# Hybrid transformer block: gated linear attention, convolution mixer and feed-forward

A Trainium2 kernel in Tile, and a series of changes to it. Each change is traced through the code, then its result is given.

The kernel runs one block over 2048 tokens of width 1024, in four blocks of 512 tokens taken two at a time as a half. Weight units are multiplied on TensorE by the seven products of `PRODUCTS`, with operands split into hi and lo float32r parts. `gate` forms the low-rank product `a` and the gate inputs `z`, `forget_gate` turns them into decays, and the attention then runs in chunks of 128 tokens with a carried state. SBUF tiles come from tagged pools with a fixed number of slots, and results pass between phases through DRAM scratch. Order follows from the tile accesses, with `placed` and `issue_after` adding order on an engine's queue and `tick` stepping the generators in `background` between products.

## The inputs

The reference program's inputs, by name, type and shape:

~~~text
x: float32 [1, 2048, 1024]
norm1_g: float32 [1, 1024]
w_in: float32 [1, 1024, 3088]
w_gate_up: float32 [1, 16, 256]
b_gate: float32 [1, 256]
gla_norm_g: float32 [1, 128]
conv_w: float32 [1, 3, 512]
w_out: float32 [1, 1024, 1024]
norm2_g: float32 [1, 1024]
w_ffn_gate: float32 [1, 1024, 2816]
w_ffn_up: float32 [1, 1024, 2816]
w_ffn_down: float32 [1, 2816, 1024]
norm_f_g: float32 [1024]
~~~

## The kernel

This version passes the check below. Parts that the changes do not touch are left out, as marked.

~~~python
from contextlib import ExitStack
from collections import deque
from itertools import chain
import concourse.bass as bass
import concourse.tile as tile
from concourse import mybir
from concourse._compat import with_exitstack
from concourse.masks import make_identity
F32 = mybir.dt.float32
F32R = mybir.dt.float32r
U32 = mybir.dt.uint32
AF = mybir.ActivationFunctionType
ALU = mybir.AluOpType
PSUM = bass.MemoryType.PSUM
DRAM = bass.MemoryType.DRAM
P = 128
D = 1024
SEQ = 2048
PB = 512
NB = SEQ // PB
KD = D // P
PT = PB // P
HEADS = 4
DFF = 2816
NF = DFF // P
GROUPS = (0, 2, 5, 8)
LAST_GROUP = GROUPS[-1]
EARLY = 7
EPS = 1e-6
PRODUCTS = [
    ("A11", "B11"), ("S1", "T1"), ("S2", "T2"), ("A12", "B21"),
    ("S3", "T3"), ("S4", "B22"), ("A22", "T4"),
]
LATER = ("B21", "T3", "B22", "T4")
WHOLE = ("T3", "B22", "T4")
C_G1, C_G2, C_GF, C_BG, C_GN, C_CW = 0, 8, 16, 24, 26, 27
N_SMALL = 39
@with_exitstack
def tile_hymba_block(ctx, tc, x, xt, win, wa, wgu, wout, wffn, wdown, wdown_first, small, out):
    nc = tc.nc
    act, dve, pool, pe = nc.scalar, nc.vector, nc.gpsimd, nc.tensor
    def pool_of(name, bufs, **kw):
        return ctx.enter_context(tc.tile_pool(name=name, bufs=bufs, **kw))
# ... lines 44 to 52 left out
    mixer = mixing.enter_context(tc.tile_pool(name="mixer", bufs=1))
    mtiny = mixing.enter_context(tc.tile_pool(name="mtiny", bufs=2))
    bx = [mixing.enter_context(tc.tile_pool(name="bx", bufs=11)), None]
    ident = mixer.tile([P, P], F32, name="ident")
    make_identity(nc, ident)
    ones = const.tile([P, P], F32, name="ones")
    dve.memset(ones[:], 1.0)
    mask = mixer.tile([P, 2, P], F32, name="mask")
    dve.memset(mask[:], 1.0)
    pool.affine_select(
        out=mask[:], in_=mask[:], compare_op=ALU.is_ge, fill=0.0, base=0,
        pattern=[[0, 2], [1, P]], channel_multiplier=-1,
    )
    one_t = ones[:, 0:1]
    eps = const.tile([P, 1], F32, name="eps")
    dve.memset(eps[:], EPS)
    sml = const.tile([P, N_SMALL], F32, name="sml")
    nc.sync.dma_start(sml[:], small)
    wz = mixer.tile([P, 2, 256], F32R, name="wz")
    wa_sb = mixer.tile([P, 23 * 32], F32R, name="wa_sb")
    dve.memset(wa_sb[:].bitcast(F32), 0.0)
    scores = mixer.tile([P, HEADS, P], F32, name="scores")
    dve.memset(scores[:], 0.0)
    carry = mixer.tile([P, HEADS, P], F32, name="carry")
    dve.memset(carry[:], 0.0)
    state = [mixer.tile([P, P], F32, name=f"state{i}") for i in range(2)]
    halo = mixer.tile([P, 4, 2], F32, name="halo")
    dve.memset(halo[:], 0.0)
    def scratch(name, n):
        return [
            [dram.tile([P, PB], F32, name=f"{name}{b}_{i}") for i in range(n)] for b in range(NB)
        ]
    s_kq, s_d, s_v, s_g = scratch("sk", 4), scratch("sd", 2), scratch("sv", 4), scratch("sg", 4)
    s_x1 = scratch("sx", KD)
    s_mix = [[dram.tile([P, 2, PB], F32, name=f"sm{b}_{k}") for k in range(4)] for b in range(NB)]
    s_gla = [dram.tile([P, HEADS, 2, PB], F32, name=f"sgla{b}") for b in range(NB)]
    s_act = [
        [
            {
                n: dram.tile([P, 2, PB], F32, name=f"sa{half}_{m}_{n}")
                for n in ("B11", "B12", "B21", "B22", "T1", "T2", "T3", "T4")
            }
            for m in range(NF // 2)
# ... lines 96 to 98 left out
    s_h2 = {n: [dram.tile([P, PB], F32, name=f"sf{n}_{k}") for k in range(4)] for n in LATER}
    def made_ahead(name, whole):
        return dram.tile([P, PB] if whole else [P, 2, PB], F32, name=name)
    s_h2p = {
        n: [made_ahead(f"sh{n}_{k}", True) for k in range(4)] for _, n in PRODUCTS
    }
    s_h1 = {
        n: [made_ahead(f"si{n}_{k}", n in WHOLE) for k in range(4)] for _, n in PRODUCTS
    }
    def col(c):
        return sml[:, c : c + 1]
    def bank(name="mm"):
        return ps.tile([P, PB], F32, name=name, tag="mm")
    def tt(name):
        return tp.tile([P, PB], F32, name=name, tag="t")
    def bt(name, shape=(P, PB)):
        return bx[0].tile(list(shape), F32, name=name, tag="b")
    def load(dst, src):
        return nc.sync.dma_start(dst, src)
    def store(dst, src):
        return nc.sync.dma_start(dst, src)
    last_hi, raw_loads = [], []
    strict, queue = [], {}
    def placed(engine, make):
        with ExitStack() as stack:
            if strict and engine in queue:
                stack.enter_context(tc.issue_after(queue[engine].ins))
            i = make()
        if strict:
            queue[engine] = i
        return i
    def split(src, hi, lo, rest="dve"):
        last_hi[:] = [placed("act", lambda: act.activation(hi, src, AF.Copy))]
        minus = (dve if rest == "dve" else pool).tensor_tensor
        return placed(rest, lambda: minus(lo, src, hi.bitcast(F32), ALU.subtract))
    def rsqrt(y, v, l, y0):
        placed("act", lambda: act.activation(l, v, AF.Ln))
        placed("act", lambda: act.activation(y0, l, AF.Exp, scale=-0.5))
        newton(y, v, l, y0)
    def newton(y, v, l, y0):
        placed("dve", lambda: dve.tensor_tensor(l, y0, y0, ALU.mult))
        placed("dve", lambda: dve.scalar_tensor_tensor(l, l, -0.5, v, ALU.mult, ALU.mult))
        placed("dve", lambda: dve.scalar_tensor_tensor(y, l, 1.5, y0, ALU.add, ALU.mult))
    def column_rstd(ssq, n, rb=None):
        rb = ssq if rb is None else rb
        tot = bank("tot")
        pe.matmul(tot[:], ones[:], ssq[:], start=True, stop=True)
        finish_rstd(rb, tot, n)
        return rb
    def both_rstd(ssq, rb):
        tot = [bank("tot") for _ in range(2)]
        for j in range(2):
            pe.matmul(tot[j][:], ones[:], ssq[j][:], start=True, stop=True)
        l, y0 = [[bt(n) for _ in range(2)] for n in ("l", "y0")]
        with tc.issue_after(last_silu[0].ins):
            last_exp[:] = [act.preload_act_table_set("natural_log_exp_and_others")]
# ... lines 155 to 167 left out
    def finish_rstd(v, tot, n, rb=None):
        l, y0 = bt("l"), bt("y0")
        act.activation(l[:], tot[:], AF.Ln, bias=eps[:], scale=1.0 / n)
        act.activation(y0[:], l[:], AF.Exp, scale=-0.5)
        dve.tensor_scalar(v[:], tot[:], 1.0 / n, EPS, ALU.mult, ALU.add)
        newton((v if rb is None else rb)[:], v[:], l[:], y0[:])
    background = []
    pace, ahead, hurry = [0], [], []
    def step():
        while background:
            try:
                next(background[0])
                return
            except StopIteration:
                background.pop(0)
    def tick():
        pace[0] += 1
        if pace[0] % 2 == 0 or hurry:
            step()
        elif ahead and pace[0] % 4 == 1:
            next(ahead[0], None)
    def begun(work, n):
        for _ in range(n):
            next(work)
            yield
    def together(*works):
        works = list(works)
        while works:
            works = [w for w in works if next(w, works) is None]
            yield
    def unhurried():
        hurry.clear()
        yield
    def pause(n):
        for _ in range(n):
            yield
    def drain_background(until=lambda: False):
        while background and not until():
            step()
    def split_op(src):
        o = opp.tile([P, 2, PB], F32R, name="op", tag="op")
        split(src, o[:, 0, :], o[:, 1, :])
        return o
    def no_operands():
        return {b: [] for _, b in PRODUCTS}
# ... lines 213 to 215 left out
        def fetch():
            if order:
                k, j = order.pop(0)
                h = bt("h")
                load(h[:], src(k, j))
                ahead.append((k, j, h))
        def quad():
            k, j, h = ahead.popleft()
            fetch()
            with tc.issue_after(last_plus[0].ins):
                scaled(col(g + k), rb[j], h)
            return h
# ... lines 228 to 252 left out
    def build_first(h, raw):
# ... lines 254 to 257 left out
        def turn(n, i, rest="dve"):
            w[n] = weight_quarter(raw[:, i, :], rest)
        def fill(n):
            for _ in range(n):
                q = w["A11"][:, 0, :]
                placed("pe", lambda: pe.matmul(warm[:], q[:, 0:P], q, start=True, stop=True))
# ... lines 264 to 272 left out
        def scale():
            k, j = next(scale_next, (None, None))
            if j is not None:
                placed("dve", lambda: scaled(col(C_G1 + k), rbs[j], h[k, j]))
# ... lines 277 to 281 left out
        for k, j in places:
# ... lines 283 to 285 left out
            x = opp.tile([P, 2, PB], F32R, name="op", tag="op")
# ... lines 287 to 308 left out
        def difference(n, ks, beside=False):
            for k in ks:
                yy, aa, bb = [h[k + dk, j][:] for dk, j in terms[n]]
                if beside:
                    pool.tensor_tensor(yy, aa, bb, ALU.subtract)
                else:
                    placed("dve", lambda: dve.tensor_tensor(yy, aa, bb, ALU.subtract))
        def parts(n, ks):
            for k in ks:
                dk, j = terms[n][0]
                ops[n].append(split_op(h[k + dk, j][:]))
# ... lines 320 to 338 left out
    def weight_quarter(src, rest="dve"):
        n = src.shape[-1]
        if n > PB // 2:
            beside.clear()
            h = wqp.tile([P, 2, PB], F32R, name="wq", tag="wq")[:, :, 0:n]
        elif beside:
            h = beside.pop()
        else:
            both = wqp.tile([P, 2, PB], F32R, name="wq", tag="wq")
# ... lines 348 to 351 left out
    def raw_weights(src):
        n = src.shape[-1]
        raw = rawp.tile([P, 4 * PB], F32, name="raw", tag="raw")[:, 0 : 4 * n]
        raw = raw.rearrange("p (a n) -> p a n", a=4)
        raw_loads.append(load(raw, src))
        return raw
    def unit_weights(w, src, raw=None):
# ... lines 359 to 361 left out
        s1 = rawp.tile([P, PB], F32, name="s1", tag="s1", bufs=1)[:, 0:n]
# ... lines 363 to 373 left out
        w["A22"] = weight_quarter(a22)
    def product_step(o, w, op, k, first, s=slice(0, PB)):
        n = len(op)
        c = slice(k * P, (k + 1) * P)
        wh, wl = w[:, 0, c], w[:, 1, c]
        xh, xl = op[k][:, 0, s], op[k][:, 1, s]
        pe.matmul(o[:, s], wh, xh, start=first and k == 0, stop=False, skip_group_check=True)
        pe.matmul(o[:, s], wh, xl, start=False, stop=False, skip_group_check=True)
        return pe.matmul(o[:, s], wl, xh, start=False, stop=k == n - 1, skip_group_check=True)
    begun_weights, last_plus = [], []
    def begin_weights(src):
        w = {}
        making = unit_weights(w, src)
        next(making)
        begun_weights.append((w, making))
    def unit(src, ops, into=None, raw=None, onto=None):
# ... lines 390 to 396 left out
        def mul(i, o=None):
            first = o is None
            o = bank() if first else o
            n, m = PRODUCTS[i]
            split_whole(late.pop(i, ()))
            for k in range(len(ops[m])):
                product_step(o, w[n], ops[m], k, first)
            tick()
            return o
        def copied(name, o, at):
            if onto is not None:
                return plus(onto[at], o)
            t = tt(name) if into is None else into[at]
            act.activation(t[:], o[:], AF.Copy)
            return t
        def plus(t, o):
            last_plus[:] = [dve.tensor_tensor(t[:], o[:], t[:], ALU.add)]
            return t
# ... lines 415 to 426 left out
        if into or onto:
            copied("c21", oa, (1, 0))
        return [(0, 0, c11, False), (1, 1, c22, False), (0, 1, c12, False), (1, 0, oa, True)]
    def settled(c, in_psum):
        if not in_psum:
            return c
        s = tt("c11")
        act.activation(s[:], c[:], AF.Copy)
        return s
    last_silu, last_exp, late = [], [], {}
    def silu(c, in_psum):
        s = tt("sg") if in_psum else c
        with ExitStack() as stack:
            if last_exp:
                stack.enter_context(tc.issue_after(last_exp[0].ins))
            last_silu[:] = [act.activation(s[:], c[:], AF.Silu)]
        return s
    def row_stats(b):
        ssq = mtiny.tile([P, PT, 2], F32, name="ssq", tag="ssq")
        def fetch(t):
            xs = [bt("xn") for _ in range(2)]
            for e, xn in enumerate(xs):
                r0 = b * PB + t * P
                load(xn[:], x[r0 : r0 + P, e * PB : (e + 1) * PB])
            return xs
        nxt = fetch(0)
        yield
        for t in range(PT):
# ... lines 455 to 457 left out
            for e, xn in enumerate(xs):
                with tc.issue_after(queue["act"].ins):
                    act.activation(xn[:], xn[:], AF.Square, accum_out=ssq[:, t, e : e + 1])
            yield
        dve.tensor_tensor(ssq[:, :, 0], ssq[:, :, 0], ssq[:, :, 1], ALU.add)
        mean_square(ssq)
        rbs[b] = rows_rstd(ssq)
    def mean_square(ssq):
        v = ssq[:, :, 0]
        placed("dve", lambda: dve.tensor_scalar(v, v, 1.0 / D, EPS, ALU.mult, ALU.add))
    def rows_rstd(ssq):
        v = ssq[:, :, 0]
        l, y0 = [mtiny.tile([P, PT], F32, name=n, tag=n) for n in ("rl", "ry")]
        rsqrt(v, v, l[:], y0[:])
        rep = bt("rep", (P, PT, P))
        all4 = v.rearrange("p (t c) -> p t c", c=1).to_broadcast([P, PT, P])
        placed("dve", lambda: dve.tensor_copy(rep[:], all4))
        rb_ps = bank("rb_ps")
        for t in range(PT):
            to = rb_ps[:, t * P : (t + 1) * P]
            placed("pe", lambda: pe.transpose(to, rep[:, t, :], ident[:]))
        return rb_ps
    rbs, raws, last_load, rows, squares = {}, {}, [], {}, {}
    def row_squares(b, t):
        placed("act", lambda: act.activation(
            rows[b, t], rows[b, t], AF.Square, accum_out=squares[b][:, t, 0:1]
        ))
    def first_loads():
        raw = rawp.tile([P, 4, PB], F32, name="raw", tag="raw")
        def load_rows(b, ts):
            if b not in squares:
                squares[b] = mtiny.tile([P, PT, 2], F32, name="ssq", tag="ssq")
            for t in ts:
                xr = opp.tile([P, 2 * PB], F32, name="xr", tag="op")
                rows[b, t] = xr[:]
                r0 = b * PB + t * P
                load(xr[:], x[r0 : r0 + P, :])
        def load_columns(b, ks):
            for k in ks:
                h = raws[k, b] = tt("h") if len(raws) < 6 else bt("h")
                last_load[:] = [load(h[:], xt[b, :, k, :])]
        load_rows(0, range(PT))
        for i in (0, 3, 1, 2):
            raw_loads.append(load(raw[:, i, :], win[0][:, i, :]))
        load_columns(0, range(4))
        for ts, ks in (((0, 1), (4, 5)), ((2,), (6,)), ((3,), (7,))):
            load_rows(1, ts)
            load_columns(0, ks)
        load_columns(1, range(KD))
        return raw
    def scaled(g, rb, h):
        return dve.scalar_tensor_tensor(h[:], h[:], g, rb[:], ALU.mult, ALU.mult)
    def gate_weights():
        raw = bt("wa", (P, KD, 32))
        load(raw[:], wa)
        wgu_sb = bt("wgu_sb", (P, 256))
        for i in range(8):
            load(wgu_sb[16 * i : 16 * i + 16, :], wgu[0:16, :])
        top = wa_sb[:, 0 : 12 * 32].rearrange("p (m f b e c) -> p m f b e c", m=2, f=3, b=2, e=2)
        low = wa_sb[:, 12 * 32 : 20 * 32].rearrange("p (m f b e c) -> p m f b e c", m=2, f=2, b=2, e=2)
        r0, r1 = [
            raw[:, s, 0:16].rearrange("p (m b) c -> p m b c", m=2) for s in (slice(0, 4), slice(4, 8))
        ]
        for m in range(2):
            for f in (1, 2):
                split(r0[:, m], top[:, m, f, :, 0, :], top[:, m, f, :, 1, :])
            split(r1[:, m], low[:, m, 1, :, 0, :], low[:, m, 1, :, 1, :])
        split(wgu_sb[:], wz[:, 0, :], wz[:, 1, :])
        strict.clear()
        yield
    def opening(difference, parts):
        for ks in ((0, 1), (2, 3)):
            difference("T1", ks)
            parts("T1", ks)
            yield
        difference("T3", range(4), True)
        for ks in ((0, 1), (2, 3)):
            difference("T2", ks)
            parts("T2", ks)
            yield
        begin_weights(win[2])
        difference("T4", range(4), True)
        yield
        for ks in ((0, 1), (2, 3)):
            parts("T3", ks)
            yield
        yield
        for k in range(4):
            parts("T4", (k,))
            yield
    def h1_ahead():
        def put(n, k, h):
            if n in WHOLE:
                store(s_h1[n][k][:], h[:])
                return
            hi, lo = [bx[0].tile([P, PB], F32R, name=e, tag="b") for e in ("hi", "lo")]
            split(h[:], hi[:], lo[:])
            for e, y in enumerate((hi, lo)):
                store(s_h1[n][k][:, e, :], y[:].bitcast(F32))
        yield from combine(lambda k, j: xt[2 + j, :, k, :], C_G1, (rbs[2], rbs[3]), put)
    def load_pairs(src):
        ops = no_operands()
        for _, n in PRODUCTS:
            ops[n] = [(load_whole if n in WHOLE else load_pair)(p) for p in src[n]]
        return ops
    def load_whole(src):
        o = opp.tile([P, 2, PB], F32R, name="op", tag="op")
        load(o[:, 1, :].bitcast(F32), src[:])
        split(o[:, 1, :].bitcast(F32), o[:, 0, :], o[:, 1, :])
        return o
    def load_pair(src):
        o = opp.tile([P, 2, PB], F32R, name="op", tag="op")
        load(o[:].bitcast(F32), src[:])
        return o
    def gate(half, ops):
        a = bank("a_ps")
        names = "B11", "T1", "B21", "B22"
        for n in names:
            for k in range(4):
                m, b = divmod(k, 2)
                q = b + {"B11": 6 * m + 2, "T1": 6 * m, "B21": 4 * m + 14, "B22": 4 * m + 12}[n]
                w = wa_sb[:, 32 * q : 32 * q + P]
                for e in range(2):
                    pe.matmul(
                        a[:], w, ops[n][k][:, e, :], start=(n, k, e) == ("B11", 0, 0),
                        stop=n == "B22" and k == 3 and e == 1, skip_group_check=True,
                    )
        a_sb = bx[0].tile([P, PB], F32R, name="a_sb", tag="b")
        act.activation(a_sb[:], a[:], AF.Copy)
        for j in range(2):
            hi, lo = [slice(64 * j + 32 * e, 64 * j + 32 * e + 32) for e in range(2)]
            dve.tensor_tensor(a_sb[lo, :], a[hi, :], a_sb[hi, :].bitcast(F32), ALU.subtract)
        yield
        for j in range(2):
            small = decays[2 * half + j] = [
                mtiny.tile([P, 2, PT], F32, name=n, tag=n, bufs=4) for n in ("em", "dn", "el")
            ]
            for i in range(2):
                z = bank("z")
                for e in range(2):
                    r = slice(64 * j, 64 * j + 64 - 32 * e)
                    w = wz[r, e, i * P : (i + 1) * P]
                    pe.matmul(z[:], w, a_sb[r, :], start=e == 0, stop=e == 1)
                forget_gate(2 * half + j, i, z, *small)
                yield
    def forget_gate(b, i, z, em, dn, el):
        bg = col(C_BG + i)
        t1, t2 = bt("g1"), bt("g2")
        act.activation(t1[:], z[:], AF.Abs, bias=bg)
        dve.tensor_scalar(t2[:], z[:], bg, 0.0, ALU.add, ALU.min)
        act.activation(t1[:], t1[:], AF.Exp, scale=-1.0)
        act.activation(t1[:], t1[:], AF.Ln, bias=one_t)
        dve.tensor_tensor(t2[:], t2[:], t1[:], ALU.subtract)
        for t in range(PT):
            s = slice(t * P, (t + 1) * P)
            dve.tensor_tensor_scan(t1[:, s], ones[:], t2[:, s], 0.0, ALU.mult, ALU.add)
        bs = t1.rearrange("p (a b) -> p a b", b=P)
        dd = t2.rearrange("p (a b) -> p a b", b=P)
        act.activation(em[:, i, :], bs[:, :, 63], AF.Exp, scale=1.0 / 16.0)
        dve.tensor_tensor(dd, bs, bs[:, :, 63:64].to_broadcast([P, PT, P]), ALU.subtract)
        act.activation(el[:, i, :], dd[:, :, P - 1], AF.Exp, scale=1.0 / 16.0)
        dve.tensor_tensor(dn[:, i, :], em[:, i, :], el[:, i, :], ALU.mult)
        store(s_d[b][i][:], t2[:])
    def in_proj(half, ops, first=None, raws=()):
        def units():
            for u in range(12) if half else (0, 1, 2, 3, 6, 7, 8, 4, 5, 9, 10, 11):
                if half or u > 1:
                    us = unit(win[u], ops, raw=raws[u] if u < len(raws) else None)
                else:
                    us = plain_unit(win[u], ops) if u else first
                if half == 0 and u == 1:
                    del ops["B12"]
                yield us
# ... lines 631 to 636 left out
        for i0 in (0, 2):
            if not half and i0:
                hurry.append(True)
                output_gate(half, units)
                hurry.clear()
            cc = {(r, j): settled(c, p) for r, j, c, p in next(units)}
            ch = {(r, j): c for r, j, c, _ in next(units)}
            for r in range(2):
                i = i0 + r
                left = halo[:, i, :]
                for j in range(2):
                    s = tp.tile([P, PB + 2], F32, name="u", tag="t")
# ... lines 649 to 659 left out
            for r, j, c, _ in next(units):
                y = cc[r, j]
                dve.tensor_tensor(y[:], c[:], y[:], ALU.mult)
                hi = tp.tile([P, PB], F32R, name="hi", tag="t")
                split(y[:], hi[:], y[:].bitcast(F32R))
                dst = s_mix[2 * half + j][i0 + r]
                store(dst[:, 0, :], hi[:].bitcast(F32))
                store(dst[:, 1, :], y[:])
    def output_gate(half, units):
        for i0 in (0, 2):
            for r, j, c, p in next(units):
                store(s_g[2 * half + j][i0 + r][:], silu(c, p)[:])
        background.append(gla_half(half))
# ... lines 673 to 695 left out
    def gla_load(b, t):
        s = slice(t * P, (t + 1) * P)
        kq, e, vt, g = [bt(n, (P, 4, P)) for n in ("kq", "ee", "vt", "gt")]
        for dst, src in ((kq, s_kq[b]), (e[:, 2:4, :], s_d[b]), (vt, s_v[b]), (g, s_g[b])):
            for i, r in enumerate(src):
                load(dst[:, i, :], r[:, s])
        act.activation(e[:, 0:2, :], e[:, 2:4, :], AF.Exp, scale=-1.0 / 16.0)
        act.activation(e[:, 2:4, :], e[:, 2:4, :], AF.Exp, scale=1.0 / 16.0)
# ... lines 704 to 708 left out
    def gla_scores(b, t, kq, kt, v, g):
        sc = [ps.tile([P, 2, P], F32, name="sc", tag="mm") for _ in range(2)]
        for i in range(2):
            for e in range(2):
                r = slice(64 * e, 64 * e + 64)
                pe.matmul(sc[e][:, i, :], kq[r, i, :], kq[r, 2 + i, :], start=True, stop=True)
        smv = scores.rearrange("p (i e) c -> p e i c", e=2)
        for e in range(2):
            dve.copy_predicated(smv[:, e], mask[:].bitcast(U32), sc[e][:])
        kt_ps = ps.tile([P, 2, P], F32, name="kt_ps", tag="mm")
        for i in range(2):
            pe.transpose(kt_ps[:, i, :], kq[:, i, :], ident[:])
        v_ps = ps.tile([P, HEADS, P], F32, name="v_ps", tag="mm")
        for h in range(HEADS):
            pe.transpose(v_ps[:, h, :], v[:, h, :], ident[:])
        act.activation(kt[:, 0:2, :], kt_ps[:], AF.Copy)
        act.activation(v[:], v_ps[:], AF.Copy)
        if b or t:
            em = decays[b][0]
            for h in range(HEADS):
                i, r = h // 2, slice(64 * (h % 2), 64 * (h % 2) + 64)
                act.activation(carry[r, h, :], state[i][r, :], AF.Copy, scale=em[r, i, t : t + 1])
        return kq, kt, v, g
    def gla_outputs(b, t, kq, kt, v, g):
        first = b == 0 and t == 0
        _, dn, el = decays[b]
        o = ps.tile([P, HEADS, P], F32, name="o_ps", tag="mm")
        for h in range(HEADS):
            pe.matmul(o[:, h, :], scores[:, h, :], v[:, h, :], start=True, stop=first)
            if not first:
                pe.matmul(o[:, h, :], kq[:, 2 + h // 2, :], carry[:, h, :], start=False, stop=True)
        if b < NB - 1 or t < PT - 1:
            kv = ps.tile([P, 2, P], F32, name="kv", tag="mm")
            for i in range(2):
                for e in range(2):
                    pe.matmul(
                        kv[64 * e : 64 * e + 64, i, :], kt[:, i, 64 * e : 64 * e + 64],
                        v[:, 2 * i + e, :], start=True, stop=True,
                    )
            for i in range(2):
                last = el[:, i, t : t + 1]
                if first:
                    dve.tensor_scalar(state[i][:], kv[:, i, :], last, None, ALU.mult)
                else:
                    kvs = mtiny.tile([P, P], F32, name="kvs", tag="kvs", bufs=1)
                    dve.tensor_scalar(kvs[:], kv[:, i, :], last, None, ALU.mult)
                    dve.scalar_tensor_tensor(
                        state[i][:], state[i][:], dn[:, i, t : t + 1], kvs[:], ALU.mult, ALU.add
                    )
        ssq, l, y0 = [mtiny.tile([P, HEADS], F32, name=n, tag=n) for n in ("hsq", "hl", "hy")]
        osb = bt("osb", (P, HEADS, P))
        for h in range(HEADS):
            act.activation(osb[:, h, :], o[:, h, :], AF.Square, accum_out=ssq[:, h : h + 1])
        dve.tensor_scalar(ssq[:], ssq[:], 1.0 / P, EPS, ALU.mult, ALU.add)
        rsqrt(ssq[:], ssq[:], l[:], y0[:])
        rs = ssq[:].rearrange("p (h c) -> p h c", c=1).to_broadcast([P, HEADS, P])
        dve.tensor_tensor(osb[:], o[:], rs, ALU.mult)
        return osb, g
    def gla_finish(b, t, osb, g):
        ot = ps.tile([P, HEADS, P], F32, name="ot", tag="mm")
        for h in range(HEADS):
            pe.transpose(ot[:, h, :], osb[:, h, :], ident[:])
        dve.scalar_tensor_tensor(osb[:], ot[:], col(C_GN), g[:], ALU.mult, ALU.mult)
        split(osb[:], g[:].bitcast(F32R), osb[:].bitcast(F32R))
        for e, y in enumerate((g, osb)):
            store(s_gla[b][:, :, e, t * P : (t + 1) * P], y[:])
    def plain_weights(src, n):
        raw = rawp.tile([P, 4, PB], F32, name="raw", tag="raw")
        load(raw[:, 0:n, :], src)
        for i in range(n):
            h = weight_quarter(raw[:, i, :])
            for k in range(4):
                yield h[:, 0, k * P : (k + 1) * P], h[:, 1, k * P : (k + 1) * P]
    def sum_squares(ssq, y, first):
        if first:
            act.activation(ssq[:], y, AF.Square)
        else:
            q = tt("q")
            act.activation(q[:], y, AF.Square)
            pool.tensor_tensor(ssq[:], ssq[:], q[:], ALU.add)
    def build_mix(half):
        def pair(b, k):
            return load_pair(s_gla[b][:, k] if k < HEADS else s_mix[b][k - HEADS])
        return [[pair(2 * half + j, k) for j in range(2)] for k in range(KD)]
    def out_proj(half, ops, ahead=None, rest=None):
        ssq = []
        ws = chain.from_iterable(plain_weights(wout[u], 4) for u in range(4))
        for d0 in range(0, KD, 2):
            o = {(e, j): bank() for e in range(2) for j in range(2)}
            for k in range(KD):
                for e in range(2):
                    wh, wl = next(ws)
                    for j in range(2):
                        m = ops[k][j]
                        pe.matmul(o[e, j][:], wh, m[:, 0, :], start=k == 0, stop=False)
                        pe.matmul(o[e, j][:], wh, m[:, 1, :], start=False, stop=False)
                    for j in range(2):
                        pe.matmul(
                            o[e, j][:], wl, ops[k][j][:, 0, :], start=False, stop=k == KD - 1
                        )
                if k == 3:
                    ys = {}
                    for e in range(2):
                        for j in range(2):
                            ys[e, j] = tt("y")
                            load(ys[e, j][:], xt[2 * half + j, :, d0 + e, :])
                if half:
                    for _ in range(1 if d0 == KD - 2 else 2):
                        next(rest if d0 == KD - 2 else ahead, None)
                tick()
            if d0 == 0:
                ssq += [
                    tiny.tile([P, PB], F32, name=f"ssx{j}", tag=f"ssx{j}", bufs=1)
# ... lines 822 to 831 left out
    def h2_first(ssq, ops):
# ... lines 833 to 835 left out
        for j in range(2):
            rb.append(tiny.tile([P, PB], F32, name="rb2", tag="rb"))
            column_rstd(ssq[j], D, rb[j])
            yield
        def put(n, k, h):
            if n in LATER:
                store(s_h2[n][k][:], h[:])
            else:
                ops[n].append(split_op(h[:]))
        yield from combine(lambda k, j: s_x1[j][k][:], C_G2, rb, put)
    def h2_rest(ops):
        hs = deque()
        order = [(n, k) for n in LATER for k in range(4)]
        def fetch():
            if order:
                n, k = order.pop(0)
                h = bt("h")
                load(h[:], s_h2[n][k][:])
                hs.append((n, h))
        for _ in range(4):
# ... lines 856 to 862 left out
    def h2_ahead(ssq):
        for _ in range(3):
            yield
        rb = [bank("rb_ps") for _ in range(2)]
        yield from both_rstd(ssq, rb)
        def put(n, k, h):
            store(s_h2p[n][k][:], h[:])
        yield from combine(lambda k, j: s_x1[2 + j][k][:], C_G2, rb, put)
    def load_h2():
        ops, loads = no_operands(), raw_loads[-1]
        for _, n in PRODUCTS:
            for k in range(4):
                o = opp.tile([P, 2, PB], F32R, name="op", tag="op")
                with tc.issue_after(loads.ins):
                    load(o[:, 1, :].bitcast(F32), s_h2p[n][k][:])
                ops[n].append(o)
        return ops
    def split_whole(ops):
        for o in ops:
            split(o[:, 1, :].bitcast(F32), o[:, 0, :], o[:, 1, :])
    def ffn_up(half, ops, raw=None):
        for m in range(NF // 2):
# ... lines 885 to 900 left out
    def split_later(dst, values):
        for n, y in values:
            store_split(dst[n], y)
            yield
    def store_split(dst, y):
        o = bx[1].tile([P, 2, PB], F32R, name="so", tag="so")
        split(y[:], o[:, 0, :], o[:, 1, :])
        store(dst[:], o[:].bitcast(F32))
    def act_op(half, m, n):
        o = opp.tile([P, 2, PB], F32R, name="op", tag="op")
        load(o[:].bitcast(F32), s_act[half][m][n][:])
        return o
    def ffn_down(half):
        y, early = {}, {}
        raw = raw_weights(wdown_first[0])
        def group_op(m, n):
            return early.pop((m, n)) if (m, n) in early else act_op(half, m, n)
        for u, m0 in enumerate(GROUPS):
# ... lines 919 to 923 left out
            if last and half:
                begun = set()
                ssq = [
                    tiny.tile([P, PB], F32, name=f"ssx{j}", tag=f"ssx{j}", bufs=1) for j in range(2)
                ]
            for d0 in range(0, KD, 2):
# ... lines 930 to 934 left out
                if u == 0:
                    for d in (d0, d0 + 1):
                        if d < KD - 1:
                            pair = opp.tile([P, 2, PB], F32, name="y", tag="op")
# ... lines 939 to 963 left out
    def finish_later(half):
        ssq = [
            tiny.tile([P, PB], F32, name=f"ssx{j}", tag=f"ssx{j}", bufs=1) for j in range(2)
# ... lines 967 to 976 left out
        for j in range(2):
# ... lines 978 to 980 left out
            for d in range(KD):
                y = bt("y")
                load(y[:], s_x1[2 * half + j][d][:])
                yield
                dve.scalar_tensor_tensor(y[:], y[:], col(C_GF + d), rb[j][:], ALU.mult, ALU.mult)
                store(out[2 * half + j, :, d, :], y[:])
    def last_unit(src, ops, b12, y, ssq):
        raw = raw_weights(src)
        w = [weight_quarter(raw[:, i, :]) for i in (0, 1, 3, 2)]
        columns = (ops["B11"], ops["B21"]), (b12, ops["B22"])
        with tc.issue_after(last_hi[0].ins):
            act.preload_act_table_set("natural_log_exp_and_others")
        known = bt("known", (P, P + KD))
        means, gains = known[:, 0:P], known[:, P : P + KD]
        dve.memset(means, 1.0 / D)
        dve.tensor_scalar(gains, sml[:, C_GF : C_GF + KD], -0.5, None, ALU.mult)
        halves = slice(0, PB // 2), slice(PB // 2, PB)
        whole = slice(0, PB)
        queues = {}
        def queued(eng, issue):
            with ExitStack() as stack:
                if eng in queues:
                    stack.enter_context(tc.issue_after(queues[eng].ins))
                queues[eng] = issue()
        def steps(o, r, j, s):
            for i in range(2):
                for k in range(len(b12)):
                    queued(pe, lambda: product_step(o, w[2 * r + i], columns[j][i], k, i == 0, s))
                    yield
        def product(r, j, s):
            o = bank()
            for _ in steps(o, r, j, s):
                pass
            return o
        def residual(o, r, j, s):
            yy = y[KD - 2 + r, j][:, s]
            queued(dve, lambda: dve.tensor_tensor(yy, o[:, s], yy, ALU.add))
            q = tt("q")
            act.activation(q[:, s], yy, AF.Square)
            return q
        def summed(tot, q, s, first=False, last=False):
            queued(pe, lambda: pe.matmul(tot[:, s], means, q[:, s], start=first, stop=last))
        def logs(j, tot, s):
            l, y0 = bt("l"), bt("y0")
            act.activation(l[:, s], tot[:, s], AF.Ln, bias=eps[:])
            act.activation(y0[:, s], l[:, s], AF.Exp, scale=-0.5)
            return l, y0
        def factor(j, tot, s, l, y0):
            rb = bank("rb")
            queued(dve, lambda: dve.tensor_tensor(l[:, s], y0[:, s], y0[:, s], ALU.mult))
            queued(
# ... lines 1032 to 1043 left out
        def scale(ds, j, s, rb):
            for d in ds:
                yy, g = y[d, j][:, s], gains[:, d : d + 1]
                queued(
                    dve,
                    lambda: dve.scalar_tensor_tensor(yy, yy, g, rb[:, s], ALU.mult, ALU.mult),
                )
                store(out[2 + j, :, d, s], yy)
        def scale_beside(ds, j, s):
            for d in ds:
                yy = y[d, j][:, s]
                pool.tensor_tensor(yy, yy, ssq[j][:, s], ALU.mult)
                store(out[2 + j, :, d, s], yy)
# ... lines 1057 to 1061 left out
        sa, sb = halves
        tot = [bank("tot") for _ in range(3)]
        o = product(0, 0, whole)
        q = residual(o, 0, 0, whole)
# ... lines 1066 to 1071 left out
        pool.tensor_tensor(ssq[1][:, sa], ssq[1][:, sa], p[:, sa], ALU.add)
        summed(tot[0], ssq[0], whole, first=True)
        o = bank()
        for n, _ in enumerate(steps(o, 1, 1, sa)):
            if n == 2:
                summed(tot[0], q7, whole, last=True)
        l0 = logs(0, tot[0], whole)
        p7 = residual(o, 1, 1, sa)
        o = product(0, 1, sb)
        summed(tot[1], ssq[1], sa, first=True)
        rb0 = factor(0, tot[0], whole, *l0)
        act.activation(ssq[0][:], rb0[:], AF.Copy)
        scale_beside(range(KD - 1), 0, whole)
        scale((KD - 1,), 0, whole, rb0)
        r = residual(o, 0, 1, sb)
        o = bank()
        for n, _ in enumerate(steps(o, 1, 1, sb)):
            if n == 0:
                summed(tot[1], p7, sa, last=True)
        l1 = logs(1, tot[1], sa)
        summed(tot[2], ssq[1], sb, first=True)
        summed(tot[2], r, sb)
        rb1 = factor(1, tot[1], sa, *l1)
        r7 = residual(o, 1, 1, sb)
        scale((0, 1), 1, sa, rb1)
        summed(tot[2], r7, sb, last=True)
        l2 = logs(1, tot[2], sb)
        scale((2, 3, 4, 5, 6, 7), 1, sa, rb1)
        rb2 = factor(1, tot[2], sb, *l2)
        act.activation(ssq[1][:, sb], rb2[:, sb], AF.Copy)
        scale_beside((0, 1), 1, sb)
        scale((2, 3, 4, 5, 6, 7), 1, sb, rb2)
    act.preload_act_table_set("natural_log_exp_and_others")
    strict.append(True)
    raw = first_loads()
    ops, first, difference, parts = build_first(raws, raw)
    hurry.append(True)
    background.extend(
        [
            opening(difference, parts), gate_weights(), gate(0, ops),
            together(row_stats(2), row_stats(3)), unhurried(), h1_ahead(),
        ]
    )
    in_proj(0, ops, first)
    drain_background(lambda: len(background) < 2)
    raws = [raw_weights(win[u]) for u in range(2)]
    ops = load_pairs(s_h1)
    first_gla = background.pop(0)
    background.extend([begun(first_gla, 10), gate(1, ops), first_gla])
    in_proj(1, ops, raws=raws)
    drain_background(lambda: (1, PT - 1) in done)
    ssq = out_proj(0, build_mix(0))
    drain_background(lambda: (3, PT - 1) in done)
    h2 = no_operands()
# ... lines 1126 to 1128 left out
    bx[:] = [
        ctx.enter_context(tc.tile_pool(name=n, bufs=bufs, reuse_waits="tile"))
# ... lines 1131 to 1140 left out
_INS = ["x", "xt", "win", "wa", "wgu", "wout", "wffn", "wdown", "wdown_first", "small"]
_OUTS = [((NB, P, KD, PB), "float32")]
def _layout(i):
# ... lines 1144 to 1149 left out
    def tiles(m, c0):
        return m[:, c0 : c0 + P].reshape(-1, P, P)
    def unit(m, c0, c1):
        t0, t1 = tiles(m, c0), tiles(m, c1)
        quads = [t0[:4], t0[4:], t1[4:], t1[:4]]
        return np.stack(quads).transpose(2, 0, 1, 3).reshape(P, 4, PB)
# ... lines 1156 to 1159 left out
    wa[:, :, :16] = w[:, a : a + 16].reshape(KD, P, 16).transpose(1, 0, 2)
    wgu = np.zeros((4, 32, 256), w.dtype)
    wgu[:, :16] = np.asarray(i["w_gate_up"])[0]
    wg, wu = np.asarray(i["w_ffn_gate"])[0], np.asarray(i["w_ffn_up"])[0]
    ff = []
    for m in range(NF // 2):
        ff += [unit(s, 2 * m * P, (2 * m + 1) * P) for s in (wg, wu)]
    def stream(m, n, group):
        t = np.stack([tiles(m, d * P) for d in range(KD)])
        t = t.reshape(KD // group, group, -1, P, P).transpose(0, 2, 1, 3, 4).reshape(n, 16, P, P)
        return t.transpose(0, 2, 1, 3).reshape(n, P, 4, PB)
    wd = np.asarray(i["w_ffn_down"])[0]
    def down(m0, n):
        us = []
        for d0 in range(0, KD, 2):
            t0, t1 = [tiles(wd, (d0 + e) * P)[2 * m0 : 2 * (m0 + n)] for e in range(2)]
            us.append(np.stack([t0[0::2], t0[1::2], t1[1::2], t1[0::2]]))
        return np.stack(us).transpose(0, 3, 1, 2, 4).reshape(-1, P, 4, n * P)
# ... lines 1178 to 1187 left out
    return {
# ... lines 1189 to 1191 left out
        "wa": wa,
        "wgu": wgu.reshape(P, 256),
        "wout": c(stream(np.asarray(i["w_out"])[0], 4, 2)),
        "wffn": c(np.stack(ff)),
# ... lines 1196 to 1199 left out
def kernel(**inputs):
# ... lines 1201 to 1208 left out
    for name in _INS:
        a = given[name]
        arrays[f"in_{name}_dram"] = a
        args.append(
            nc.dram_tensor(
# ... lines 1214 to 1216 left out
    for i, (shape, dtype) in enumerate(_OUTS):
        dt = _mybir.dt.from_np(_np.dtype(dtype))
        args.append(nc.dram_tensor(f"out_{i}_dram", shape, dt, kind="ExternalOutput").ap())
    with _tile.TileContext(nc, schedule_with_timeline_sim=True) as tc:
        tile_hymba_block(tc, *args)
    r = _run(nc, [arrays], core_ids=[0])
# ... lines 1223 to 1225 left out
~~~

## The check

Each version is built for the chip and then run in the instruction-level simulator with its race detector on. The run must end, and the outputs must be finite and agree with the reference within bounds. A version can fail by a data race (a PSUM bank conflict among them), a semaphore race, a deadlock, NaN or inf, wrong values, a read of memory that it has not written, or a refusal by the build. The simulator fills memory that was never written with NaN and refuses most reads of bytes that still belong to an earlier tile. Tile gives a tile its slot at its first write; tiles of one tag take their slots in the order in which the code first writes them, while other ready work may be reordered; a deadlock over slots is found when the kernel is built.

## Change 1, to the kernel above

~~~diff
--- before.py
+++ after.py
@@ -68,7 +68,7 @@
     dve.memset(eps[:], EPS)
     sml = const.tile([P, N_SMALL], F32, name="sml")
     nc.sync.dma_start(sml[:], small)
-    wz = mixer.tile([P, 2, 256], F32R, name="wz")
+    wgu_sb = mixer.tile([64, 256], F32, name="wgu_sb")
     wa_sb = mixer.tile([P, 23 * 32], F32R, name="wa_sb")
     dve.memset(wa_sb[:].bitcast(F32), 0.0)
     scores = mixer.tile([P, HEADS, P], F32, name="scores")
@@ -510,19 +510,12 @@
     def gate_weights():
         raw = bt("wa", (P, KD, 32))
         load(raw[:], wa)
-        wgu_sb = bt("wgu_sb", (P, 256))
-        for i in range(8):
-            load(wgu_sb[16 * i : 16 * i + 16, :], wgu[0:16, :])
-        top = wa_sb[:, 0 : 12 * 32].rearrange("p (m f b e c) -> p m f b e c", m=2, f=3, b=2, e=2)
-        low = wa_sb[:, 12 * 32 : 20 * 32].rearrange("p (m f b e c) -> p m f b e c", m=2, f=2, b=2, e=2)
-        r0, r1 = [
-            raw[:, s, 0:16].rearrange("p (m b) c -> p m b c", m=2) for s in (slice(0, 4), slice(4, 8))
-        ]
-        for m in range(2):
-            for f in (1, 2):
-                split(r0[:, m], top[:, m, f, :, 0, :], top[:, m, f, :, 1, :])
-            split(r1[:, m], low[:, m, 1, :, 0, :], low[:, m, 1, :, 1, :])
-        split(wgu_sb[:], wz[:, 0, :], wz[:, 1, :])
+        top = wa_sb[:, 0 : 12 * 32].rearrange("p (k e c) -> p k e c", e=6, c=16)
+        low = wa_sb[:, 12 * 32 : 20 * 32].rearrange("p (k e c) -> p k e c", e=4, c=16)
+        r0, r1 = raw[:, 0:4, 0:16], raw[:, 4:8, 0:16]
+        split(r0, top[:, :, 2, :], top[:, :, 3, :])
+        split(r0, top[:, :, 4, :], top[:, :, 5, :])
+        split(r1, low[:, :, 2, :], low[:, :, 3, :])
         strict.clear()
         yield
     def opening(difference, parts):
@@ -574,30 +567,25 @@
         names = "B11", "T1", "B21", "B22"
         for n in names:
             for k in range(4):
-                m, b = divmod(k, 2)
-                q = b + {"B11": 6 * m + 2, "T1": 6 * m, "B21": 4 * m + 14, "B22": 4 * m + 12}[n]
+                q = {"B11": 3 * k + 1, "T1": 3 * k, "B21": 2 * k + 13, "B22": 2 * k + 12}[n]
                 w = wa_sb[:, 32 * q : 32 * q + P]
                 for e in range(2):
                     pe.matmul(
                         a[:], w, ops[n][k][:, e, :], start=(n, k, e) == ("B11", 0, 0),
                         stop=n == "B22" and k == 3 and e == 1, skip_group_check=True,
                     )
-        a_sb = bx[0].tile([P, PB], F32R, name="a_sb", tag="b")
+        a_sb = bt("a_sb")
         act.activation(a_sb[:], a[:], AF.Copy)
-        for j in range(2):
-            hi, lo = [slice(64 * j + 32 * e, 64 * j + 32 * e + 32) for e in range(2)]
-            dve.tensor_tensor(a_sb[lo, :], a[hi, :], a_sb[hi, :].bitcast(F32), ALU.subtract)
         yield
         for j in range(2):
             small = decays[2 * half + j] = [
                 mtiny.tile([P, 2, PT], F32, name=n, tag=n, bufs=4) for n in ("em", "dn", "el")
             ]
             for i in range(2):
-                z = bank("z")
-                for e in range(2):
-                    r = slice(64 * j, 64 * j + 64 - 32 * e)
-                    w = wz[r, e, i * P : (i + 1) * P]
-                    pe.matmul(z[:], w, a_sb[r, :], start=e == 0, stop=e == 1)
+                z, r = bank("z"), slice(32 * j, 32 * j + 32)
+                pe.matmul(
+                    z[:], wgu_sb[r, i * P : (i + 1) * P], a_sb[r, :], start=True, stop=True
+                )
                 forget_gate(2 * half + j, i, z, *small)
                 yield
     def forget_gate(b, i, z, em, dn, el):
@@ -1104,6 +1092,8 @@
     act.preload_act_table_set("natural_log_exp_and_others")
     strict.append(True)
     raw = first_loads()
+    for i in range(4):
+        load(wgu_sb[16 * i : 16 * i + 16, :], wgu[0:16, :])
     ops, first, difference, parts = build_first(raws, raw)
     hurry.append(True)
     background.extend(
~~~

The change replaces the split `wz` with a plain `wgu_sb` of 64 rows loaded in the prologue, repacks `wa_sb` in per-`k` blocks with new `q` offsets, and feeds an unsplit F32 `a_sb` to one `z` matmul. Two things are to be checked: whether each `q` window of `wa_sb` puts the right 16-column parts on rows 0 to 63 of `a`, and whether `wgu_sb[r]` pairs with `a_sb[r]` for each `j`.

Counted in units of 32 columns, `top` gives each `k` three: 3k stays zero from the memset, 3k + 1 and 3k + 2 each hold hi then lo of `r0`. `low` gives each `k` two: 12 + 2k zero, 13 + 2k hi and lo of `r1`. A matmul is `lhsT.T @ rhs` (the Trainium skill, "TensorE: Matmul & The Clock Gate"), so a window's first unit lands on rows 0 to 31 of `a` and its second on rows 32 to 63. `B11` meets its weights in both. `T1` and `B22` meet zero, then their weights. `B21` meets its weights, then a zero unit, unit 20 for k = 3. The removed windows gave j = 0 and j = 1 these same terms. The last window ends at unit 22 of 23.

Four loads put `wgu[0:16, :]` on all 64 rows of `wgu_sb`, a `mixer` tile with its own slot. For each `j`, `r` takes 32 rows of both operands: 16 hi-weight sums and 16 lo-weight sums, each group facing one copy. The contraction adds them, and F32 operands need no remainder term. Each `z` belongs to block `j`.

Verdict: it passes the check.

Result: the version passed the check.

## Change 2, on top of change 1

~~~diff
--- before.py
+++ after.py
@@ -567,7 +567,8 @@
         names = "B11", "T1", "B21", "B22"
         for n in names:
             for k in range(4):
-                q = {"B11": 3 * k + 1, "T1": 3 * k, "B21": 2 * k + 13, "B22": 2 * k + 12}[n]
+                m, b = divmod(k, 2)
+                q = b + {"B11": 6 * m + 2, "T1": 6 * m, "B21": 4 * m + 14, "B22": 4 * m + 12}[n]
                 w = wa_sb[:, 32 * q : 32 * q + P]
                 for e in range(2):
                     pe.matmul(
@@ -744,11 +745,12 @@
                         state[i][:], state[i][:], dn[:, i, t : t + 1], kvs[:], ALU.mult, ALU.add
                     )
         ssq, l, y0 = [mtiny.tile([P, HEADS], F32, name=n, tag=n) for n in ("hsq", "hl", "hy")]
-        osb = bt("osb", (P, HEADS, P))
+        sq = mtiny.tile([P, P], F32, name="sq", tag="rep")
         for h in range(HEADS):
-            act.activation(osb[:, h, :], o[:, h, :], AF.Square, accum_out=ssq[:, h : h + 1])
+            act.activation(sq[:], o[:, h, :], AF.Square, accum_out=ssq[:, h : h + 1])
         dve.tensor_scalar(ssq[:], ssq[:], 1.0 / P, EPS, ALU.mult, ALU.add)
         rsqrt(ssq[:], ssq[:], l[:], y0[:])
+        osb = bt("osb", (P, HEADS, P))
         rs = ssq[:].rearrange("p (h c) -> p h c", c=1).to_broadcast([P, HEADS, P])
         dve.tensor_tensor(osb[:], o[:], rs, ALU.mult)
         return osb, g
~~~

The change computes `q` in `gate` from `m, b = divmod(k, 2)`, and sends the squares in `gla_outputs` to an `mtiny` tile `sq`, with `osb` requested after `rsqrt`. Two things are to be checked: whether `sq` and the later first write of `osb` leave every tile a slot, and whether each `q` selects the block of `wa_sb` that `gate_weights` fills for that `k`.

`sq` is an `mtiny` tile that four Squares write and nothing reads, so it is free after the fourth. `osb` is now first written by `dve.tensor_tensor(osb[:], o[:], rs, ALU.mult)`. Between its old and new first write only the Squares, `dve.tensor_scalar` and `rsqrt` intervene, and they write only `mtiny` tiles, so the order on tag `"b"` stands and every tile finds a slot.

In units of 32 columns, `gate_weights` fills 3k + 1 and 3k + 2 from `r0` and 13 + 2k from `r1`; 3k and 12 + 2k stay zero. `B11` with k = 0 now starts at unit 2, so its second unit is 3, which is zero, and j = 1 loses that term. With k = 1 it starts at 3, and j = 0 loses the term. `T1` with k = 1 starts at 1 and meets the weights of k = 0 in both row groups. `B21` with k = 0 starts at 14: zero, then the weights of k = 1. Only 6 of the 16 starts are right.

Every unit is finite, so the wrong `a` flows through `z` into `forget_gate`, and the decays and the output are wrong.

Verdict: it gives wrong values.

Result: the version gave wrong values.

~~~text
output 0 (1, 2048, 1024): relative error 1.631e-01 (under 2e-2 is asked for); farthest at (0, 1908, 16): -2.6366615295410156 for 0.5289938449859619
~~~

## Change 3, on top of change 1

~~~diff
--- before.py
+++ after.py
@@ -744,11 +744,12 @@
                         state[i][:], state[i][:], dn[:, i, t : t + 1], kvs[:], ALU.mult, ALU.add
                     )
         ssq, l, y0 = [mtiny.tile([P, HEADS], F32, name=n, tag=n) for n in ("hsq", "hl", "hy")]
-        osb = bt("osb", (P, HEADS, P))
+        sq = mtiny.tile([P, P], F32, name="sq", tag="rep")
         for h in range(HEADS):
-            act.activation(osb[:, h, :], o[:, h, :], AF.Square, accum_out=ssq[:, h : h + 1])
+            act.activation(sq[:], o[:, h, :], AF.Square, accum_out=ssq[:, h : h + 1])
         dve.tensor_scalar(ssq[:], ssq[:], 1.0 / P, EPS, ALU.mult, ALU.add)
         rsqrt(ssq[:], ssq[:], l[:], y0[:])
+        osb = bt("osb", (P, HEADS, P))
         rs = ssq[:].rearrange("p (h c) -> p h c", c=1).to_broadcast([P, HEADS, P])
         dve.tensor_tensor(osb[:], o[:], rs, ALU.mult)
         return osb, g
~~~

The change writes the squares in `gla_outputs` to a `[P, P]` tile `sq` from `mtiny`, shared by the four heads, and requests `osb` after `rsqrt`. Two things are to be checked: whether `ssq` receives every head's sum while `sq` is overwritten and `mtiny` still fits in SBUF, and whether the tag `"b"` slots suffice with `osb` first written at the `tensor_tensor`.

Each Square names its own column, `accum_out=ssq[:, h : h + 1]`. The accumulator output adds the results inside the engine (the Trainium skill, "ScalarE activation tables"), so no sum is read back from `sq`. The four heads overwrite `sq`, which has no reader, and `dve.tensor_scalar` reads `ssq` as a tracked dependency on all four. A `[P, P]` F32 tile is 512 bytes per partition, 1024 for the two slots of `mtiny`. `wgu_sb` takes 1024 bytes in `mixer` where the kernel printed above holds 2048 for `wz`. Both pools belong to the `mixing` stack, so their sum does not exceed that kernel's.

`osb` is first written by `dve.tensor_tensor(osb[:], o[:], rs, ALU.mult)`. Between the first Square and that line, `ssq`, `l`, `y0` and `sq` are all `mtiny` tiles, and `gla_outputs` does not yield. No tag `"b"` tile is therefore first written in between: the order on the tag is unchanged, and `osb` takes its slot later and keeps it for a shorter time. The multiplication fills all four heads of `osb` before `gla_finish` transposes them.

Verdict: it passes the check.

Result: the version passed the check.

## Change 4, on top of change 3

~~~diff
--- before.py
+++ after.py
@@ -1093,7 +1093,8 @@
     act.preload_act_table_set("natural_log_exp_and_others")
     strict.append(True)
     raw = first_loads()
-    for i in range(4):
+    wgu_sb = bt("wgu_sb", (P, 256))
+    for i in range(8):
         load(wgu_sb[16 * i : 16 * i + 16, :], wgu[0:16, :])
     ops, first, difference, parts = build_first(raws, raw)
     hurry.append(True)
~~~

The change rebinds `wgu_sb` after `first_loads()` to a `[P, 256]` tile of tag `"b"` from `bt`, and fills it with eight loads in place of four. Two things are to be checked: whether both `gate` calls read loaded rows of this `wgu_sb` while it still owns its slot, and whether the tag `"b"` tiles written after it, such as `rep`, can each obtain one of the 11 slots.

`gate` looks up `wgu_sb` when it runs, so both calls use the rebound tile. Eight loads cover its 128 rows and the matmuls read rows 0 to 63, so the data are there. The slot is released only after the last reader, in `gate(1, ops)`, so the tile holds one slot of tag `"b"` from the prologue on.

`first_loads` makes 16 column tiles, and `tt("h") if len(raws) < 6 else bt("h")` puts 10 of them in tag `"b"`. `wgu_sb` is written next and takes slot 11 of 11. `rep`, written in `rows_rstd` by `dve.tensor_copy(rep[:], all4)`, would be the twelfth.

No holder can leave. `scale` rewrites each `h[k, j]` with `rbs[j]`, and that bank is filled by transposing a `rep`; the second block's `rep` stands behind the first on the same tag. So the 10 `h` tiles wait for `rep`. `wgu_sb` waits for the matmuls of `gate`, whose `T1` operands `parts` splits from scaled `h` tiles. `rep` waits for a slot from these eleven, and the circle is closed.

Verdict: it deadlocks.

Result: the version deadlocked.

~~~text
DeadlockException: Deadlock detected!
Tile rep_552 (needed by I-553, InstTensorCopy from kernel.py::474) is waiting for a slot of tag 'b' of pool 'bx' (bufs=11); all of that tag's slots are held by h_502, h_506, h_508, h_510, h_512, h_514, h_516, h_518, h_520, h_522, wgu_sb_524.
Tile raw_884 (needed by I-885, InstDMACopy from kernel.py::117) is waiting for a slot of tag 'raw' (without tag= or offset=, a tile's tag is its name) of pool 'rawp' (bufs=2); all of that tag's slots are held by raw_469, raw_767.
If the tiles on a line above must be live at the same time, raise bufs= for their tag or give some of them another tag.
  line 1212, in kernel: with _tile.TileContext(nc, schedule_with_timeline_sim=True) as tc:
~~~

## Change 5, to the kernel above

~~~diff
--- before.py
+++ after.py
@@ -574,8 +574,7 @@
         names = "B11", "T1", "B21", "B22"
         for n in names:
             for k in range(4):
-                m, b = divmod(k, 2)
-                q = b + {"B11": 6 * m + 2, "T1": 6 * m, "B21": 4 * m + 14, "B22": 4 * m + 12}[n]
+                q = {"B11": 3 * k + 1, "T1": 3 * k, "B21": 2 * k + 13, "B22": 2 * k + 12}[n]
                 w = wa_sb[:, 32 * q : 32 * q + P]
                 for e in range(2):
                     pe.matmul(
~~~

The change computes `q` in `gate` directly from `k`, as `3 * k + 1`, `3 * k`, `2 * k + 13` and `2 * k + 12`, and leaves the filling of `wa_sb` as it was. Two things are to be checked: whether each `q` starts at the `wa_sb` block that `gate_weights` fills for that `k`, and whether rows `64 * j` of `a` gather the sums that `a_sb` and `wz` expect.

`gate_weights` still views `wa_sb` as `(m f b e c)`. In units of 32 columns, `top` has unit 6m + 2f + b and `low` has unit 12 + 4m + 2f + b, with k = 2m + b and f = 0 left zero. The start for `k` is therefore b + 6m + 2 for `B11`: units 2, 3, 8, 9. The diff takes 1, 4, 7, 10. For `T1` it takes 0, 3, 6, 9 where the layout has 0, 1, 6, 7. `B21` is off for k = 0 and 2, and `B22` for k = 1 and 3. Only 6 of 16 starts are right.

Rows 64j to 64j + 31 of `a` are what `a_sb` and `wz` take as block `j`; the next 32 rows of `a_sb` are overwritten with the remainder. Row 64 comes from the window's third unit. `B11` with k = 0 thus gives j = 0 unit 1, which is zero, and j = 1 unit 3, the weights of k = 1. `T1` with k = 1 gives j = 0 unit 3, weights where zero belongs. The values are finite but wrong, and they reach the output through `z`, `forget_gate` and the decays.

Verdict: it gives wrong values.

Result: the version gave wrong values.

~~~text
output 0 (1, 2048, 1024): relative error 1.720e-01 (under 2e-2 is asked for); farthest at (0, 269, 602): 0.5277729630470276 for -3.2776572704315186
~~~
